# A change to a kernel

A Trainium2 kernel in Tile for eight cores. Each change is traced through the code before it is run; then its result is given, and at the end why.

## The inputs

From the reference program:

~~~python
D_MODEL = 1024
BATCH = 1
SEQ = 256
DEPTH = 2
HG_HEADS = 4
HG_DK = 128
HG_DV = 128
HG_WIDTH = HG_HEADS * HG_DV
HG_CHUNK = 64
DA_HEADS = 4
DA_HEAD_DIM = 64
DA_V_DIM = 2 * DA_HEAD_DIM
DA_WIDTH = DA_HEADS * DA_V_DIM
Q_BLOCK = 128
D_FF = 2816
N_EXPERTS = 8
TOP_K = 2
D_FF_EXPERT = 3584
N_DENSE = (DEPTH + 1) // 2
N_MOE = DEPTH // 2
ADA_CHUNKS = 6
EPS = 1e-6
IN_SIZES = (HG_HEADS * HG_DK, HG_HEADS * HG_DK, HG_WIDTH, HG_WIDTH,
            DA_HEADS * 2 * DA_HEAD_DIM, DA_HEADS * 2 * DA_HEAD_DIM, DA_WIDTH,
            D_MODEL, D_MODEL)
D_IN = sum(IN_SIZES)
kernel_name = "hybrid_hgrn2_diffattn_moe_adaln"
_drawn_inputs = setup_float32
def setup_float32(seed: int = 0) -> dict:
    key = jax.random.key(0)
    ks = jax.random.split(key, 24)
    f32 = jnp.float32
    D = D_MODEL
    def nrm(k, shape, scale):
        return jax.random.normal(k, shape, f32) * scale
    def gain(k, shape):
        return 1.0 + 0.05 * jax.random.normal(k, shape, f32)
    return {
        "x": nrm(ks[0], (BATCH, SEQ, D), 1.0),
        "c": nrm(ks[1], (BATCH, D), 1.0),
        "ada_w": nrm(ks[2], (DEPTH, D, ADA_CHUNKS * D), 0.5 * D ** -0.5),
        "ada_b": nrm(ks[3], (DEPTH, ADA_CHUNKS * D), 0.02),
        "norm_mix_g": gain(ks[4], (DEPTH, D)),
        "norm_ffn_g": gain(ks[5], (DEPTH, D)),
        "w_in": nrm(ks[6], (DEPTH, D, D_IN), D ** -0.5),
        "hgrn_lb_logits": nrm(ks[7], (DEPTH, HG_HEADS * HG_DK), 0.5),
        "hgrn_norm_g": gain(ks[8], (DEPTH, HG_DV)),
        "da_qnorm_g": gain(ks[9], (DEPTH, DA_HEAD_DIM)),
        "da_knorm_g": gain(ks[10], (DEPTH, DA_HEAD_DIM)),
        "da_lambda": nrm(ks[11], (DEPTH, 4, DA_HEAD_DIM), 0.1),
        "da_subln_g": gain(ks[12], (DEPTH, DA_V_DIM)),
        "w_branch_a": nrm(ks[13], (DEPTH, HG_WIDTH, D), HG_WIDTH ** -0.5),
        "w_branch_b": nrm(ks[14], (DEPTH, DA_WIDTH, D), DA_WIDTH ** -0.5),
        "w_out": nrm(ks[15], (DEPTH, D, D), D ** -0.5),
        "ffn_w1": nrm(ks[16], (N_DENSE, D, D_FF), D ** -0.5),
        "ffn_w3": nrm(ks[17], (N_DENSE, D, D_FF), D ** -0.5),
        "ffn_w2": nrm(ks[18], (N_DENSE, D_FF, D), D_FF ** -0.5),
        "moe_router": nrm(ks[19], (N_MOE, D, N_EXPERTS), D ** -0.5),
        "moe_w1": nrm(ks[20], (N_MOE, N_EXPERTS, D, D_FF_EXPERT), D ** -0.5),
        "moe_w3": nrm(ks[21], (N_MOE, N_EXPERTS, D, D_FF_EXPERT), D ** -0.5),
        "moe_w2": nrm(ks[22], (N_MOE, N_EXPERTS, D_FF_EXPERT, D), D_FF_EXPERT ** -0.5),
    }
def setup_float32(seed=0):
    import zlib
    import numpy as np
    out = dict(_drawn_inputs(seed))
    spreads = {}
    factors = {'hgrn_norm_g': 4.492,
     'da_qnorm_g': 5.262,
     'da_knorm_g': 4.406,
     'da_lambda': 2.669,
     'da_subln_g': 4.607}
    for name, (base, spread) in spreads.items():
        noise = np.random.default_rng([zlib.crc32(name.encode()), seed]).standard_normal(out[name].shape)
        drawn = base * np.exp(spread * noise) if base else spread * noise
        out[name] = __import__('jax').numpy.asarray(drawn.astype(out[name].dtype))
    for name, factor in factors.items():
        out[name] = (out[name] * factor).astype(out[name].dtype)
    return out
def setup_inputs():
    return {k: jnp.asarray(v).astype(jnp.bfloat16) for k, v in setup_float32(0).items()}
~~~

## The kernel

This version passes the check below. Parts that the changes do not touch are left out, as marked.

~~~python
import math
import numpy as np
import ml_dtypes
import concourse.bass as bass
from concourse import mybir
G8 = [list(range(8))]
BF = mybir.dt.bfloat16
FH = mybir.dt.float16
F32 = mybir.dt.float32
I32 = mybir.dt.int32
A = mybir.ActivationFunctionType
O = mybir.AluOpType
X = mybir.AxisListType.X
CORES = ("core_a", "core_b", "hbm")
# ... lines 15 to 21 stand in the diff
    return {
        "ada_w": (None, None, CORES),
        "ada_b": (None, CORES),
        "hgrn_lb_logits": (None, ("core_b", "hbm")),
        "w_branch_a": (None, None, CORES),
        "w_branch_b": (None, None, CORES),
        "w_out": (None, None, CORES),
# ... lines 29 to 32 left out
        "moe_w1": (None, CORES, None, None),
        "moe_w3": (None, CORES, None, None),
# ... lines 35 to 41 stand in the diff
    b[:, 256:384] = np.triu(np.ones((128, 128)), 1)
    b[:, 384:512] = np.arange(1, 129)[None, :]
    s = np.arange(128)[:, None] % 32
    t = np.arange(32)[None, :]
    for i, B in enumerate([32, 16, 8, 4, 2]):
# ... lines 47 to 52 stand in the diff
        slope = 2.0 ** (-8.0 * (r % 4 + 1) / 4)
        q = np.arange(128)[:, None]
        k = np.arange(256)[None, :]
        d0 = q - k[:, :128]
        d1 = q + 128 - k
        per[r, :, 8:136] = np.where(d0 >= 0, -slope * d0, NEG)
        per[r, :, 136:392] = np.where(d1 >= 0, -slope * d1, NEG)
    return b.astype(ml_dtypes.bfloat16), per.astype(ml_dtypes.bfloat16)
def kernel(tc, ins, outs):
    nc = tc.nc
    V, S, P, T = nc.vector, nc.scalar, nc.gpsimd, nc.tensor
    out = outs[0]
    pid = nc.partition_id()
    cb, cper = _tables()
    tb_b = nc.inline_tensor(cb, name="tabb")
    tb_p = nc.inline_tensor(cper, name="tabp")
    with tc.sbuf_pool(name="cst", bufs=1) as cst, \
# ... lines 70 to 72 left out
        def psum(dt=F32):
            return pp.tile([128, 512 if dt == F32 else 1024], dt, name="psb", tag="psb")
        def after(inst, marker):
            if marker is not None:
                tc.add_manual_dep(inst.ins, marker.ins.name, mybir.DependencyInfo(mybir.DependencyClass.Sync, mybir.DependencyReason.DATA),
                                  reason="weight stream pacing")
        acts, pend = [], []
        def order_only(inst, prev):
            tc.add_manual_dep(inst.ins, prev.ins.name, mybir.DependencyInfo(mybir.DependencyClass.NoSync, mybir.DependencyReason.SCHED_ONLY),
                              reason="activation table order")
        def act(*a, **kw):
            inst = S.activation(*a, **kw)
            for p in pend:
                order_only(inst, p)
            acts.append(inst)
            if len(acts) > 3:
                pend.clear()
            return inst
# ... lines 91 to 106 left out
        def kp(ap):
            return ap.rearrange("(k p) c -> p k c", p=128)
        def view(key, n, c, off=0):
            return ring(key)[:, off:off + n * c].rearrange("p (k c) -> p k c", c=c)
        pieces = []
        def piece(key, off, n, c, src, parts=128):
            pieces.append((key, off, n, c, src, parts))
        def add_ada(l):
            src = kp(ins["ada_w"][l])
            for h in range(2):
                piece(f"ada{l}{h}", 0, 4, 768, src[:, 4 * h:4 * h + 4])
        def add_win(l):
            src = kp(ins["w_in"][l])
            base = (pid % 4) * 128 + (pid // 4) * 2048
            for j in (1, 0, 2, 3):
                piece(f"wA{l}", 1024 * j, 8, 128, src[:, :, bass.ds(base + 512 * j, 128)])
            for j in range(2):
                piece(f"wB{l}", 1024 * j, 8, 128, src[:, :, bass.ds(pid * 128 + 3584 + 1024 * j, 128)])
# ... lines 125 to 131 stand in the diff
        piece("f1", 0, 8, 352, kp(ins["ffn_w1"][0]))
        piece("f3", 0, 8, 352, kp(ins["ffn_w3"][0]))
        piece("f2", 0, 2, 1024, kp(ins["ffn_w2"][0, 0:256]))
        piece("f2", 2048, 1, 1024, ins["ffn_w2"][0, 256:352].unsqueeze(1), 96)
# ... lines 136 to 138 left out
        for c in range(7):
            for nm, w in (("g", "moe_w1"), ("u", "moe_w3")):
# ... lines 141 to 147 left out
        def stream(n, marker=None):
            for _ in range(n):
                if ptr[0] >= len(pieces):
                    return
                key, off, k, c, src, parts = pieces[ptr[0]]
                if key not in ring_tiles and len(order) >= RING and order[len(order) - RING] not in consumed:
                    return
                ptr[0] += 1
                dst = view(key, k, c, off)
                if parts < 128:
# ... lines 158 to 191 stand in the diff
        iota1 = cB[:, 384:512]
        maskt = cB[:, 512:704].rearrange("p (l t) -> p l t", t=32)
        abias = cP[:, 8:392]
        onest = cst.tile([128, 128], BF, name="onest")
        P.memset(onest[:], 1.0)
        ones = onest[:]
        onesf = cst.tile([128, 256], F32, name="onesf")
        P.memset(onesf[:], 1.0)
        epst = cst.tile([128, 1], F32, name="epst")
        V.memset(epst[:], EPS)
        idh = cst.tile([128, 128], FH, name="idh")
# ... lines 203 to 274 stand in the diff
                shb = cst.tile([128, 2, 8], FH, name=f"shb{l}")
                V.tensor_copy(shb[:], fv[:, 0:4:3])
                own_t = cst.tile([128, 5, 8], F32, name=f"ownt{l}")
                oh = onehot[:].unsqueeze(1).broadcast_to([128, 2, 8])
                V.tensor_tensor(own_t[:, 0:2], res[:], oh, O.mult)
                V.tensor_tensor(own_t[:, 2:4], fv[:, 2:6:3], oh, O.mult)
                V.tensor_tensor(own_t[:, 4], fv[:, 3], onehot[:], O.mult)
                own = cst.tile([128, 5], F32, name=f"own{l}")
                V.tensor_reduce(own[:], own_t[:], X, O.add)
                return dict(fv=fv, a=res, shb=shb, own=own)
# ... lines 285 to 297 left out
            for t in range(2):
                T.transpose(ps[:, 128 * t:128 * t + 128], xo[:, t], ident)
            V.tensor_copy(xr[:], ps[:, 0:256])
            hT = xe.tile([128, 8, 256], FH, name="hT")
            for k in range(8):
                if k % 4 == 0:
                    ps = psum(dt=FH)
                pv = ps[:].rearrange("p (k t) -> p k t", k=4)
                for t in range(2):
                    T.transpose(pv[:, k % 4, 128 * t:128 * t + 128], xn[:, t, 128 * k:128 * k + 128], idh[:])
                if k % 2:
# ... lines 309 to 314 stand in the diff
            def bcast_rstd(full, tag):
# ... lines 316 to 326 stand in the diff
            def send_x(a_own):
                pay = wk.tile([128, 130], F32, name="pay", tag="pay")
                V.tensor_scalar(pay[:].bitcast(FH)[:, 0:256], xr[:], a_own, None, O.mult)
                sq = wk.tile([128, 256], BF, name="sqx", tag="sqx")
                act(sq[:], xr[:], A.Square)
                ps = psum()
                for t in range(2):
                    T.matmul(ps[:, t:t + 1], sq[:, 128 * t:128 * t + 128], ones[:, 0:1], start=True, stop=True)
                V.tensor_copy(pay[:, 128:130], ps[:, 0:2])
                return gather("x", pay[:])
            def sigmoid(dst, x, bias=None):
                if bias is None:
                    act(dst, x, A.Exp, scale=-1.0)
                else:
                    act(dst, x, A.Exp, scale=-1.0, bias=bias)
                V.tensor_scalar(dst, dst, 1e18, 1.0, O.min, O.add)
# ... lines 343 to 349 stand in the diff
                if R is not None:
                    psb = psum()
                    for j in range(6):
                        for k in range(8):
                            T.matmul(psb[:, j:j + 1], wcol(j)[:, k], bias_sh[:, k:k + 1], start=k == 0, stop=k == 7)
# ... lines 355 to 390 stand in the diff
                mk = None
                for k in range(4):
                    m = T.matmul(psA[:, 0:256], wpa[:, k], oall[:, k], start=k == 0, stop=k == 3)
                    mk = mk or m
# ... lines 395 to 398 left out
                V.tensor_tensor(ya[:, 0], psA[:, 0:256], sg[:, 0], O.mult)
                V.tensor_tensor(ya[:, 1], psB[:, 0:256], sg[:, 1], O.mult)
# ... lines 401 to 407 stand in the diff
                    m = T.matmul(ps[:, 0:256], wo[:, k], yall[:, k], start=k == 0, stop=k == 7)
                    mk = mk or m
                done(f"wB{l}")
                V.scalar_tensor_tensor(xr[:], ps[:, 0:256], AD[l]["own"][:, 2:3], xr[:], O.mult, O.add)
                yield mk
            def head_norm(wk, o, n, lhsT, gain, dst, tag):
                sq = wk.tile([128, 256], BF, name="hsq", tag="hsq" + tag)
                act(sq[:], o, A.Square)
                ps = psum()
                T.matmul(ps[:, 0:256], lhsT, sq[:], start=True, stop=True)
# ... lines 418 to 529 stand in the diff
                vt = wk.tile([128, 2, 128], FH, name="vt_d")
                V.tensor_copy(vt[:], psv[:, 0:256].rearrange("p (t c) -> p t c", t=2))
# ... lines 532 to 535 left out
                for c in range(2):
                    pr = slice(64 * c, 64 * c + 64)
                    ps = psum()
                    T.matmul(ps[:, 0:128], qn[pr, 0:128], kn[pr, 0:128], start=True, stop=True)
                    T.matmul(ps[:, 128:384], qn[pr, 128:256], kn[pr, :], start=True, stop=True)
                    V.tensor_tensor(sc[:, c], ps[:, 0:384], abias, O.add)
                    for i in range(2):
                        cr = slice(128 * i, 128 + 256 * i)
# ... lines 544 to 547 left out
                V.reciprocal(rl[:], lsum[:])
                V.tensor_scalar(rl[:, 2:4], rl[:, 2:4], nlam[:, l:l + 1], None, O.mult)
                w = wk.tile([128, 384], FH, name="wda")
                for i in range(2):
                    cr = slice(128 * i, 128 + 256 * i)
                    V.tensor_scalar(pe[:, 1, cr], pe[:, 1, cr], rl[:, 2 + i:3 + i], None, O.mult)
                    V.scalar_tensor_tensor(w[:, cr], pe[:, 0, cr], rl[:, i:i + 1], pe[:, 1, cr], O.mult, O.add)
                psw = psum(dt=FH)
                for i in range(3):
# ... lines 557 to 568 stand in the diff
                rs = wk.tile([128, 256], F32, name="hrso")
                rstd_from(rs[:], ps[:, 0:256], 128)
                V.tensor_tensor(op[:], og[:], rs[:], O.mult)
            mx0 = mixer(0, hT, None, None)
            mk = next(mx0)
            stream(9, mk)
            mk = next(mx0)
            xes.__exit__(None, None, None)
            stream(1, mk)
# ... lines 578 to 584 stand in the diff
            psb = psum()
            for i in range(2):
# ... lines 587 to 593 left out
            Rf = bcast_rstd(xa32, "f")
            with tc.sbuf_pool(name="ffp", bufs=1, reuse_waits="tile") as wf:
                table(SET_SILU)
                hid = wf.tile([128, 3, 256], BF, name="hid")
                mk = None
                for j in range(3):
                    c = cw[j]
                    tt = wf.tile([128, 2, 256], F32, name="ftt", tag=f"ftt{j}")
                    for i in range(2):
                        ps = psum()
                        for k in range(8):
                            m = T.matmul(ps[0:c, 0:256], fw(i)[:, k, 128 * j:128 * j + c], xa[:, k, 0:256], start=k == 0, stop=k == 7)
                            mk = mk or m
# ... lines 607 to 614 left out
                for d in range(8):
# ... lines 616 to 621 left out
                    else:
                        act(fo[:, d], ps[:, 0:256], A.Copy)
# ... lines 624 to 626 left out
                fr = gather("f", fo[:], rearrange="R p S f -> S p R f")
            ps = psum()
            mk = None
            for r in range(8):
                m = T.matmul(ps[:, 0:256], ident, fr[:, r], start=r == 0, stop=r == 7)
                mk = mk or m
# ... lines 633 to 639 stand in the diff
            mk = next(mx1)
            stream(1, mk)
            mk = next(mx1)
            stream(1, mk)
            pay = wk.tile([128, 154], F32, name="payr")
            xa2 = wk.tile([128, 256], FH, name="xa2")
            V.tensor_scalar(xa2[:], xr[:], AD1["own"][:, 1:2], None, O.mult)
            sq = wk.tile([128, 256], BF, name="sqx", tag="sqx")
            act(sq[:], xr[:], A.Square)
            shr = wk.tile([128, 128], FH, name="shr")
            V.tensor_copy(shr[:], AD1["own"][:, 4:5].broadcast_to([128, 128]))
            pst = psum(dt=FH)
            for t in range(2):
                T.transpose(pst[:, 128 * t:128 * t + 128], xa2[:, 128 * t:128 * t + 128], idh[:])
            psl = psum()
            T.matmul(psl[:, 18:26], shr[:], rt[:], start=True, stop=True)
            for t in range(2):
                T.matmul(psl[:, 9 * t:9 * t + 8], xa2[:, 128 * t:128 * t + 128], rt[:], start=True, stop=True)
                T.matmul(psl[:, 9 * t + 8:9 * t + 9], sq[:, 128 * t:128 * t + 128], ones[:, 0:1], start=True, stop=True)
# ... lines 659 to 665 stand in the diff
                rv = red[:, 0:18].rearrange("p (t c) -> p t c", c=9)
                rstd = wm.tile([128, 2], F32, name="mrstd")
                rstd_from(rstd[:], rv[:, :, 8], 1024)
                lg = wm.tile([128, 2, 8], F32, name="lg")
                for t in range(2):
                    V.scalar_tensor_tensor(lg[:, t], rv[:, t, 0:8], rstd[:, t:t + 1], red[:, 18:26], O.mult, O.add)
# ... lines 672 to 702 left out
                def select(dst, P_):
                    mk = None
                    for h in range(2):
                        ps = psum()
                        for k in range(4):
                            for t in range(2):
                                m = T.matmul(ps[:, 128 * k:128 * k + 128], rx[:, 4 * h + k, 128 * t:128 * t + 128], P_[:, t], start=t == 0, stop=t == 1)
                                mk = mk or m
# ... lines 711 to 713 left out
                mk = select(hE, Psel)
# ... lines 715 to 767 left out
                for t in range(2):
                    T.transpose(ps[:, 128 * t:128 * t + 128], xr[:, 128 * t:128 * t + 128], cF[:])
                g2r = wm.tile([128, 128], F32, name="g2r")
                V.tensor_copy(g2r[:], AD1["own"][:, 3:4].broadcast_to([128, 128]))
                T.matmul(ps[:, 256:384], g2r[:], cF[:], start=True, stop=True)
                V.tensor_copy(xtok[:], ps[:, 0:384].rearrange("p (a c) -> p a c", a=3))
                ps = psum()
                for r in range(8):
                    T.matmul(ps[:, 0:256], ident, mr[:, r].rearrange("p t c -> p (t c)"), start=r == 0, stop=r == 7)
                zf = wm.tile([128, 2, 128], F32, name="zf")
                zb = wm.tile([128, 2, 128], BF, name="zb")
# ... lines 779 to 785 stand in the diff
        P2 = wo.tile([128, 2, 128], FH, name="P2")
        for t in range(2):
            V.tensor_scalar(P2[:, t], iota1, pm[:, 2 + t:3 + t], rstd[:, t:t + 1], O.is_equal, O.mult)
        h2 = wo.tile([128, 8, 128], FH, name="h2")
# ... lines 790 to 817 left out
~~~

## The check

Each version is built for the chip and then run in the instruction-level simulator with its race detector on. The run must end, and the outputs must be finite and agree with the reference within bounds. A version can fail by a data race, a semaphore race, a deadlock, NaN or inf, wrong values, a read of memory that it has not written, or a refusal by the build. The simulator fills memory that was never written with NaN and refuses most reads of bytes that still belong to an earlier tile. Tile gives a tile its slot at its first write; tiles of one tag take their slots in the order in which the code first writes them, while other ready work may be reordered; a deadlock over slots is found when the kernel is built.

## Change 1, to the kernel above

~~~diff
--- before.py
+++ after.py
@@ -15,7 +15,7 @@
 EPS = 1e-6
 NEG = -1e30
 LV = [256, 128, 64, 32, 16, 8, 4, 2]
-RING = 13
+RING = 15
 SET_LN = "natural_log_exp_and_others"
 SET_SILU = "silu_and_others"
 def input_shard_spec():
@@ -35,7 +35,7 @@
         "moe_w2": (None, CORES, None, None),
     }
 def _tables():
-    b = np.zeros((128, 704), np.float32)
+    b = np.zeros((128, 708), np.float32)
     b[:, 0:128] = np.eye(128)
     b[0:64, 128:192] = 1.0
     b[64:128, 192:256] = 1.0
@@ -47,6 +47,7 @@
         h = B // 2
         b[:, 512 + 32 * i:544 + 32 * i] = (s // B == t // B) & (s % B < h) & (t % B >= h)
     b[:, 672:704] = s == t
+    b[:, 704:708] = np.arange(128)[:, None] // 32 == np.arange(4)[None, :]
     per = np.zeros((8, 128, 8 + 384), np.float32)
     for r in range(8):
         per[r, :, r] = 1.0
@@ -125,7 +126,7 @@
         def add_out(l):
             piece(f"wB{l}", 2048, 4, 128, kp(ins["w_branch_a"][l]))
             piece(f"wB{l}", 2560, 4, 128, kp(ins["w_branch_b"][l]))
-            piece(f"wB{l}", 3072, 8, 128, kp(ins["w_out"][l]))
+            piece(f"wB{l}", 3072, 8, 128, ins["w_out"][l].rearrange("(p k) c -> p k c", k=8))
         add_ada(0)
         add_win(0)
         add_out(0)
@@ -158,34 +159,39 @@
                     dst = dst[0:parts]
                 after(nc.sync.dma_start(out=dst, in_=src), marker)
         table(SET_LN)
+        crow = cst.tile([8, 128], BF, name="crow")
         rows = cst.tile([128, 128], BF, name="rows")
         V.memset(rows[:], 0.0)
-        cB = cst.tile([128, 704], BF, name="cB")
+        cB = cst.tile([128, 708], BF, name="cB")
         cP = cst.tile([128, 392], BF, name="cP")
-        nc.scalar.dma_start(out=rows[0:8, :], in_=ins["c"][0].rearrange("(k p) -> k p", p=128))
+        nc.sync.dma_start(out=crow[:], in_=ins["c"][0].rearrange("(k p) -> k p", p=128))
         nc.scalar.dma_start(out=cB[:], in_=tb_b[:, :])
-        stream(2)
+        stream(1)
+        R_AB, R_NM, R_NF, R_HG, R_SL, R_LB, R_QN, R_KN, R_LV = 8, 20, 36, 52, 54, 56, 58, 60, 62
+        nc.scalar.dma_start(out=rows[8:20, :], in_=ins["ada_b"].rearrange("l (j p) -> (l j) p", p=128))
+        nc.scalar.dma_start(out=rows[20:36, :], in_=ins["norm_mix_g"].rearrange("l (j p) -> (l j) p", p=128))
+        nc.scalar.dma_start(out=rows[36:52, :], in_=ins["norm_ffn_g"].rearrange("l (j p) -> (l j) p", p=128))
+        stream(1)
         xes = tc.sbuf_pool(name="entry", bufs=1)
         xe = xes.__enter__()
         xt = xe.tile([128, 2, 1024], BF, name="xt")
         nc.sync.dma_start(out=xt[:], in_=ins["x"][0].rearrange("(t p) d -> p t d", p=128))
-        R_AB, R_NM, R_NF, R_HG, R_SL, R_LB, R_QN, R_KN, R_LV = 8, 20, 36, 52, 54, 56, 58, 60, 62
-        nc.scalar.dma_start(out=rows[8:20, :], in_=ins["ada_b"].rearrange("l (j p) -> (l j) p", p=128))
-        nc.scalar.dma_start(out=rows[20:36, :], in_=ins["norm_mix_g"].rearrange("l (j p) -> (l j) p", p=128))
-        nc.scalar.dma_start(out=rows[36:52, :], in_=ins["norm_ffn_g"].rearrange("l (j p) -> (l j) p", p=128))
-        nc.scalar.dma_start(out=rows[52:54, :], in_=ins["hgrn_norm_g"][:, :])
-        nc.scalar.dma_start(out=rows[54:56, :], in_=ins["da_subln_g"][:, :])
-        nc.scalar.dma_start(out=rows[56:58, :], in_=ins["hgrn_lb_logits"][:, :])
-        for hh in range(2):
-            nc.scalar.dma_start(out=rows[58:60, 64 * hh:64 * hh + 64], in_=ins["da_qnorm_g"][:, :])
-            nc.scalar.dma_start(out=rows[60:62, 64 * hh:64 * hh + 64], in_=ins["da_knorm_g"][:, :])
-        nc.scalar.dma_start(out=rows[62:70, 0:64], in_=ins["da_lambda"].rearrange("l a d -> (l a) d"))
+        xo = xe.tile([128, 2, 128], BF, name="xo")
+        nc.scalar.dma_start(out=cP[:], in_=tb_p[bass.ds(pid, 1)].rearrange("o p c -> (o p) c"))
+        stream(4)
+        rows2 = cst.tile([128, 128], BF, name="rows2")
+        P.memset(rows2[:], 0.0)
+        nc.scalar.dma_start(out=rows2[52:54, :], in_=ins["hgrn_norm_g"][:, :])
+        nc.scalar.dma_start(out=rows2[54:56, :], in_=ins["da_subln_g"][:, :])
+        nc.scalar.dma_start(out=rows2[56:58, :], in_=ins["hgrn_lb_logits"][:, :])
+        for R_, nm in ((R_QN, "da_qnorm_g"), (R_KN, "da_knorm_g")):
+            nc.scalar.dma_start(out=rows2[R_:R_ + 2, :].rearrange("l (h d) -> l h d", h=2),
+                                in_=ins[nm][:, :].unsqueeze(1).broadcast_to([2, 2, 64]))
+        nc.scalar.dma_start(out=rows2[62:70, 0:64], in_=ins["da_lambda"].rearrange("l a d -> (l a) d"))
         rt = cst.tile([128, 8], BF, name="rt")
         nc.scalar.dma_start(out=rt[:], in_=ins["moe_router"][0])
-        nc.sync.dma_start(out=cP[:], in_=tb_p[bass.ds(pid, 1)].rearrange("o p c -> (o p) c"))
-        xo = xe.tile([128, 2, 128], BF, name="xo")
+        stream(2)
         nc.sync.dma_start(out=xo[:], in_=ins["x"][0].rearrange("(t p) d -> p t d", p=128)[:, :, bass.ds(pid * 128, 128)])
-        stream(6)
         ident = cB[:, 0:128]
         bones = cB[:, 128:256]
         triu = cB[:, 256:384]
@@ -203,72 +209,57 @@
         V.tensor_copy(idh[:], ident)
         cF = cst.tile([128, 128], F32, name="cF")
         P.tensor_copy(cF[:], ident)
+        vec = cst.tile([128, 128], F32, name="vec")
+        ps = psum(dt=BF)
+        T.transpose(ps[:, 0:8], crow[:], ident[0:8, 0:8])
+        tmp = cst.tile([128, 4, 8], F32, name="cst_tmp")
+        V.tensor_copy(tmp[:, 3], ps[:, 0:8])
+        act(tmp[:, 0], tmp[:, 3], A.Exp, scale=-1.0)
+        V.tensor_scalar(tmp[:, 1], tmp[:, 0], 1e18, 1.0, O.min, O.add)
+        V.reciprocal(tmp[:, 2], tmp[:, 1])
+        cs = cst.tile([128, 8], FH, name="cs")
+        V.tensor_tensor(cs[:], tmp[:, 3], tmp[:, 2], O.mult)
         ps = psum(dt=BF)
         T.transpose(ps[:, 0:128], rows[:], ident)
-        vec = cst.tile([128, 128], F32, name="vec")
-        V.tensor_copy(vec[:], ps[:, 0:128])
-        tmp = cst.tile([128, 4, 8], F32, name="cst_tmp")
-        act(tmp[:, 0], vec[:, 0:8], A.Exp, scale=-1.0)
-        V.tensor_scalar(tmp[:, 1], tmp[:, 0], 1.0, None, O.add)
-        V.reciprocal(tmp[:, 2], tmp[:, 1])
-        cs = cst.tile([128, 8], FH, name="cs")
-        V.tensor_tensor(cs[:], vec[:, 0:8], tmp[:, 2], O.mult)
+        V.tensor_copy(vec[:, 8:52], ps[:, 8:52])
         onehot = cst.tile([128, 8], F32, name="onehot")
         V.tensor_copy(onehot[:], cP[:, 0:8])
-        lvv = vec[:, R_LV:R_LV + 8].rearrange("p (l b) -> p l b", b=2)
-        lamp = cst.tile([128, 4], F32, name="lamp")
-        V.tensor_tensor(lamp[:], lvv[:, :, 0], lvv[:, :, 1], O.mult)
-        lampb = cst.tile([128, 2, 4], BF, name="lampb")
-        V.tensor_copy(lampb[:, 0], lamp[:])
-        V.tensor_tensor(lampb[:, 1], lamp[:], lampb[:, 0], O.subtract)
-        ps = psum()
-        for i in range(2):
-            T.matmul(ps[:, 0:4], ones, lampb[:, i], start=i == 0, stop=i == 1)
-        lams = cst.tile([128, 4], F32, name="lams")
-        act(lams[:], ps[:, 0:4], A.Exp)
-        nlam = cst.tile([128, 2], F32, name="nlam")
-        lam_init = [0.8 - 0.6 * math.exp(-0.3 * l) for l in range(2)]
-        gq = cst.tile([128, 2], F32, name="gq")
-        gsl = cst.tile([128, 2], F32, name="gsl")
-        V.tensor_scalar(gq[:], vec[:, R_QN:R_QN + 2], 0.125, None, O.mult)
-        for l in range(2):
-            V.tensor_tensor(nlam[:, l:l + 1], lams[:, 2 * l + 1:2 * l + 2], lams[:, 2 * l:2 * l + 1], O.subtract)
-            V.tensor_scalar(nlam[:, l:l + 1], nlam[:, l:l + 1], -lam_init[l], None, O.add)
-            V.tensor_scalar(gsl[:, l:l + 1], vec[:, R_SL + l:R_SL + l + 1], 1.0 - lam_init[l], None, O.mult)
-        lb = cst.tile([128, 4], F32, name="lb")
-        V.tensor_tensor(lb[:, 0:1], vec[:, R_LB:R_LB + 1], vec[:, R_LB + 1:R_LB + 2], O.subtract)
-        act(lb[:, 1:2], lb[:, 0:1], A.Exp)
-        V.tensor_scalar(lb[:, 1:2], lb[:, 1:2], 1.0, None, O.add)
-        V.reciprocal(lb[:, 2:3], lb[:, 1:2])
-        V.tensor_scalar(lb[:, 3:4], lb[:, 2:3], -1.0, 1.0, O.mult, O.add)
         agt = {}
         for n, sh, dt in (("ada0", [128, 8, 6], F32), ("ada1", [128, 8, 6], F32), ("o", [128, 8, 256], FH), ("y", [128, 8, 256], FH),
-                          ("x", [128, 8, 130], F32), ("f", [128, 8, 256], BF), ("r", [128, 8, 154], F32),
-                          ("m", [128, 8, 2, 128], BF), ("z", [128, 2, 1024], BF)):
+                          ("x", [128, 8, 154], F32), ("f", [128, 8, 256], BF)):
             agt[n] = wk.tile(sh, dt, name="ag_" + n)
+        agv = {n: agt[n][:] for n in ("ada0", "ada1", "o", "y", "f")}
+        agv["x"] = agt["x"][:, :, 0:130]
+        agv["r"] = agt["x"][:]
+        agv["m"] = agt["f"][:].rearrange("p r (t c) -> p r t c", t=2)
+        agv["z"] = agt["o"][:].bitcast(BF).rearrange("p r f -> p (r f)").rearrange("p (t d) -> p t d", t=2)
         nsem = 13
         with tc.collective(replica_groups=G8, shared_outs=[t[:] for t in agt.values()], sems=nsem) as cc:
             sem_i = [0]
-            def gather(name, src, repeat="R p f -> S p R f", rearrange=None):
+            def gather(name, src, repeat="R p f -> S p R f", rearrange=None, sizes=None):
                 sem = cc.sems[sem_i[0]]
                 sem_i[0] += 1
-                dst = agt[name]
+                dst = agv[name]
                 if rearrange:
-                    inc = cc.remote_dma_broadcast_einops(dst[:], src, remote_sem=sem, rearrange=rearrange)
+                    inc = cc.remote_dma_broadcast_einops(dst, src, remote_sem=sem, rearrange=rearrange)
                 else:
-                    inc = cc.remote_dma_broadcast_einops(dst[:], src, remote_sem=sem, repeat=repeat)
-                cc.wait_inc(sem, inc, acquire=[dst[:]])
+                    inc = cc.remote_dma_broadcast_einops(dst, src, remote_sem=sem, repeat=repeat, sizes=sizes)
+                cc.wait_inc(sem, inc, acquire=[dst])
                 return dst
             def ada_layer(l):
                 ps = psum()
-                for j in range(6):
-                    for k in range(8):
-                        T.matmul(ps[:, j:j + 1], view(f"ada{l}{k // 4}", 4, 768)[:, k % 4, 128 * j:128 * j + 128], cs[:, k:k + 1], start=k == 0, stop=k == 7)
+                for h in range(2):
+                    for j in range(6):
+                        for k in range(4):
+                            T.matmul(ps[:, 6 * h + j:6 * h + j + 1], view(f"ada{l}{h}", 4, 768)[:, k, 128 * j:128 * j + 128],
+                                     cs[:, 4 * h + k:4 * h + k + 1], start=k == 0, stop=k == 3)
                 done(f"ada{l}0", f"ada{l}1")
                 mine = wk.tile([128, 6], F32, name="ada_m", tag=f"ada_m{l}")
-                V.tensor_tensor(mine[:], ps[:, 0:6], vec[:, R_AB + 6 * l:R_AB + 6 * l + 6], O.add)
+                adb = wk.tile([128, 6], F32, name="ada_b", tag=f"ada_b{l}")
+                V.tensor_tensor(adb[:], ps[:, 0:6], vec[:, R_AB + 6 * l:R_AB + 6 * l + 6], O.add)
+                V.tensor_tensor(mine[:], ps[:, 6:12], adb[:], O.add)
                 full = gather(f"ada{l}", mine[:])
-                fv = full[:].rearrange("p r j -> p (r j)").rearrange("p (c k) -> p c k", k=8)
+                fv = full.rearrange("p r j -> p (r j)").rearrange("p (c k) -> p c k", k=8)
                 res = cst.tile([128, 2, 8], F32, name=f"adaA{l}")
                 V.scalar_tensor_tensor(res[:, 0], fv[:, 1], 1.0, vec[:, R_NM + 8 * l:R_NM + 8 * l + 8], O.add, O.mult)
                 V.scalar_tensor_tensor(res[:, 1], fv[:, 4], 1.0, vec[:, R_NF + 8 * l:R_NF + 8 * l + 8], O.add, O.mult)
@@ -309,6 +300,37 @@
                     act(hT[:, k], pv[:, k % 4], A.Identity, scale=AD0["a"][:, 0, k:k + 1], bias=AD0["fv"][:, 0, k:k + 1])
                 else:
                     V.tensor_scalar(hT[:, k], pv[:, k % 4], AD0["a"][:, 0, k:k + 1], AD0["fv"][:, 0, k:k + 1], O.mult, O.add)
+            ps = psum(dt=BF)
+            T.transpose(ps[:, 0:128], rows2[:], ident)
+            V.tensor_copy(vec[:, 52:128], ps[:, 52:128])
+            lvv = vec[:, R_LV:R_LV + 8].rearrange("p (l b) -> p l b", b=2)
+            lamp = cst.tile([128, 4], F32, name="lamp")
+            V.tensor_tensor(lamp[:], lvv[:, :, 0], lvv[:, :, 1], O.mult)
+            lampb = cst.tile([128, 2, 4], BF, name="lampb")
+            V.tensor_copy(lampb[:, 0], lamp[:])
+            V.tensor_tensor(lampb[:, 1], lamp[:], lampb[:, 0], O.subtract)
+            ps = psum()
+            for i in range(2):
+                T.matmul(ps[:, 0:4], ones, lampb[:, i], start=i == 0, stop=i == 1)
+            lams = cst.tile([128, 4], F32, name="lams")
+            act(lams[:], ps[:, 0:4], A.Exp)
+            nlam = cst.tile([128, 2], F32, name="nlam")
+            lam_init = [0.8 - 0.6 * math.exp(-0.3 * l) for l in range(2)]
+            gq = cst.tile([128, 2], F32, name="gq")
+            gsl = cst.tile([128, 2], F32, name="gsl")
+            V.tensor_scalar(gq[:], vec[:, R_QN:R_QN + 2], 0.125, None, O.mult)
+            for l in range(2):
+                V.tensor_tensor(nlam[:, l:l + 1], lams[:, 2 * l + 1:2 * l + 2], lams[:, 2 * l:2 * l + 1], O.subtract)
+                V.tensor_scalar(nlam[:, l:l + 1], nlam[:, l:l + 1], -lam_init[l], None, O.add)
+                V.tensor_scalar(gsl[:, l:l + 1], vec[:, R_SL + l:R_SL + l + 1], 1.0 - lam_init[l], None, O.mult)
+            lb = cst.tile([128, 4], F32, name="lb")
+            V.tensor_tensor(lb[:, 0:1], vec[:, R_LB:R_LB + 1], vec[:, R_LB + 1:R_LB + 2], O.subtract)
+            act(lb[:, 1:2], lb[:, 0:1], A.Exp)
+            V.tensor_scalar(lb[:, 1:2], lb[:, 1:2], 1.0, None, O.add)
+            V.reciprocal(lb[:, 2:3], lb[:, 1:2])
+            V.tensor_scalar(lb[:, 3:4], lb[:, 2:3], -1.0, 1.0, O.mult, O.add)
+            lnp = cst.tile([128, 1], F32, name="lnp")
+            act(lnp[:], lb[:, 3:4], A.Ln)
             def rstd_from(dst, src, n):
                 act(dst, src, A.Ln, scale=1.0 / n, bias=epst[:])
                 return act(dst, dst, A.Exp, scale=-0.5)
@@ -316,11 +338,11 @@
                 tot = wk.tile([128, 2], F32, name="tot", tag="tot" + tag)
                 V.tensor_reduce(tot[:], full[:, :, 128:130].rearrange("p r t -> p t r"), X, O.add)
                 rstd_from(tot[:], tot[:], 1024)
-                rep = wk.tile([128, 2, 128], F32, name="rep", tag="rep")
+                rep = wk.tile([128, 2, 128], FH, name="rep", tag="rep")
                 V.tensor_copy(rep[:], tot[:].unsqueeze(2).broadcast_to([128, 2, 128]))
                 ps = psum()
                 for t in range(2):
-                    T.matmul(ps[:, 128 * t:128 * t + 128], rep[:, t], cF[:], start=True, stop=True)
+                    T.matmul(ps[:, 128 * t:128 * t + 128], rep[:, t], idh[:], start=True, stop=True)
                 R = wk.tile([128, 256], F32, name="R", tag="R")
                 act(R[:], ps[:, 0:256], A.Copy)
                 return R
@@ -343,7 +365,11 @@
                 act(dst, dst, A.Ln)
                 act(dst, dst, A.Exp, scale=-1.0)
             def mixer(l, hsrc, R, bias_sh):
-                pj = wk.tile([128, 6, 256], F32, name="pj", tag="pj")
+                pj = wk.tile([128, 2, 256], F32, name="pj", tag="pj")
+                qk = wk.tile([128, 2, 256], FH, name="qk", tag="qk")
+                vb = wk.tile([128, 256], FH, name="vb", tag="vb")
+                gt = wk.tile([128, 2, 256], F32, name="gt", tag="gt")
+                dst = [qk[:, 1], pj[:, 0], vb[:], pj[:, 1], gt[:, 0], gt[:, 1]]
                 bias = None
                 def wcol(j):
                     return view(f"wA{l}", 8, 128, 1024 * j) if j < 4 else view(f"wB{l}", 8, 128, 1024 * (j - 4))
@@ -355,36 +381,41 @@
                     bias = wk.tile([128, 6], F32, name="pbias")
                     V.tensor_copy(bias[:], psb[:, 0:6])
                     R = R()
-                def block(j):
+                def block_mm(j):
                     ps = psum()
                     first = None
                     for k in range(8):
                         m = T.matmul(ps[:, 0:256], wcol(j)[:, k], hsrc[:, k, 0:256], start=k == 0, stop=k == 7)
                         first = first or m
+                    return ps, first
+                def block_ev(j, ps):
                     if R is None:
-                        act(pj[:, j], ps[:, 0:256], A.Copy)
+                        act(dst[j], ps[:, 0:256], A.Copy)
                     else:
-                        V.tensor_tensor(pj[:, j], ps[:, 0:256], R[:], O.mult)
-                        act(pj[:, j], pj[:, j], A.Identity, bias=bias[:, j:j + 1])
-                    return first
-                mk = block(1)
-                block(0)
-                block(2)
-                block(3)
+                        t = wk.tile([128, 256], F32, name="evt", tag=f"evt{j % 2}")
+                        V.tensor_tensor(t[:], ps[:, 0:256], R[:], O.mult)
+                        act(dst[j], t[:], A.Identity, bias=bias[:, j:j + 1])
+                mk = None
+                for j in (1, 0, 2, 3):
+                    ps, m = block_mm(j)
+                    block_ev(j, ps)
+                    mk = mk or m
                 done(f"wA{l}")
+                ps4 = block_mm(4)[0]
+                ps5 = block_mm(5)[0]
                 op = wk.tile([128, 256], FH, name="op", tag="op")
                 yield mk
                 with tc.If(pid < 4) as cmp:
                     with tc.sbuf_pool(name=f"hgp{l}", bufs=1, reuse_waits="tile") as ph:
-                        hg_body(l, pj, op, ph)
+                        hg_body(l, pj, qk, vb, op, ph)
                 with cmp.Else():
                     with tc.sbuf_pool(name=f"dap{l}", bufs=1, reuse_waits="tile") as ph:
-                        da_body(l, pj, op, ph)
+                        da_body(l, pj, qk, vb, op, ph)
                 oall = gather("o", op[:])
-                block(4)
-                block(5)
+                block_ev(4, ps4)
+                block_ev(5, ps5)
                 sg = wk.tile([128, 2, 256], F32, name="sg", tag="sg")
-                sigmoid(sg[:], pj[:, 4:6])
+                sigmoid(sg[:], gt[:])
                 wpa = view(f"wB{l}", 8, 128, 2048)
                 wo = view(f"wB{l}", 8, 128, 3072)
                 psA = psum()
@@ -401,7 +432,7 @@
                 yb = wk.tile([128, 256], FH, name="yb", tag="yb")
                 V.tensor_tensor(yb[:], ya[:, 0], ya[:, 1], O.add)
                 yield mk
-                yall = gather("y", yb[:])
+                yall = gather("y", yb[:], repeat="R (a b) f -> S (R a) b f", sizes={"b": 8})
                 ps = psum()
                 mk = None
                 for k in range(8):
@@ -418,112 +449,115 @@
                 rs = wk.tile([128, 256], F32, name="hrs", tag="hrs" + tag)
                 rstd_from(rs[:], ps[:, 0:256], n)
                 V.scalar_tensor_tensor(dst, o, gain, rs[:], O.mult, O.mult)
-            def hg_body(l, pj, op, wk):
-                q, z, vi, g = pj[:, 0], pj[:, 1], pj[:, 2], pj[:, 3]
+                return ps
+            def hg_body(l, pj, qk, vb, op, wk):
+                z, g = pj[:, 0], pj[:, 1]
                 a = wk.tile([128, 4, 256], F32, name="hga")
                 na, e, ln, ls = a[:, 0], a[:, 1], a[:, 2], a[:, 3]
                 V.scalar_tensor_tensor(na, z, -1.0, z, O.mult, O.min)
                 act(e, na, A.Exp)
                 act(ln, e, A.Ln, bias=1.0)
                 V.scalar_tensor_tensor(ls, z, 0.0, ln, O.min, O.subtract)
-                kt = wk.tile([128, 256], F32, name="hgk")
+                kd = wk.tile([128, 256], F32, name="hgkd")
                 f = wk.tile([128, 256], F32, name="hgf")
+                b2 = wk.tile([128, 2, 256], F32, name="hgb")
                 act(f[:], ls, A.Exp)
-                P.tensor_tensor(kt[:], ls, z, O.subtract)
-                act(kt[:], kt[:], A.Exp)
-                if l == 1:
+                if l == 0:
+                    V.tensor_tensor_scan(b2[:, 1], onesf[:], ls, 0.0, O.mult, O.add)
+                    V.tensor_tensor(kd[:], ls, z, O.subtract)
+                    act(qk[:, 0], kd[:], A.Exp)
+                else:
+                    V.tensor_tensor(kd[:], ls, z, O.subtract)
                     V.tensor_scalar(f[:], f[:], lb[:, 3:4], lb[:, 2:3], O.mult, O.add)
                     V.tensor_scalar(f[:], f[:], 1e-18, None, O.max)
                     act(ls, f[:], A.Ln)
-                    V.tensor_scalar(kt[:], kt[:], lb[:, 3:4], None, O.mult)
-                b = wk.tile([128, 256], F32, name="hgb")
-                V.tensor_tensor_scan(b[:], onesf[:], ls, 0.0, O.mult, O.add)
+                    act(qk[:, 0], kd[:], A.Exp, bias=lnp[:])
+                    V.tensor_tensor_scan(b2[:, 1], onesf[:], ls, 0.0, O.mult, O.add)
+                V.tensor_scalar(b2[:, 0], b2[:, 1], -1.0, None, O.mult)
+                D = wk.tile([128, 7, 256], F32, name="hgD")
+                F = wk.tile([128, 7, 256], FH, name="hgF")
                 Wl = wk.tile([128, 8, 256], FH, name="hgW")
-                D = wk.tile([128, 7, 256], F32, name="hgD")
-                qk = wk.tile([128, 2, 256], FH, name="hgqk")
-                act(qk[:, 0], q, A.Copy)
-                act(qk[:, 1], kt[:], A.Copy)
-                for i, B in enumerate(LV[:7]):
-                    h = B // 2
-                    n = 256 // B
-                    bv = b[:].rearrange("p (n b) -> p n b", b=B)
-                    dv = D[:, i].rearrange("p (n b) -> p n b", b=B)
-                    wv = Wl[:, i].rearrange("p (n b) -> p n b", b=B)
-                    qv = q.rearrange("p (n b) -> p n b", b=B)
-                    kv = kt[:].rearrange("p (n b) -> p n b", b=B)
-                    V.tensor_tensor(dv, bv, bv[:, :, h - 1:h].broadcast_to([128, n, B]), O.subtract)
-                    act(dv[:, :, 0:h], dv[:, :, 0:h], A.Exp, scale=-1.0)
-                    act(dv[:, :, h:B], dv[:, :, h:B], A.Exp)
-                    V.tensor_tensor(wv[:, :, h:B], dv[:, :, h:B], qv[:, :, h:B], O.mult)
-                    P.tensor_tensor(wv[:, :, 0:h], dv[:, :, 0:h], kv[:, :, 0:h], O.mult)
-                P.tensor_tensor(Wl[:, 7], f[:], q, O.mult)
+                def halves(tile, h, mid):
+                    n = 128 // h
+                    if mid:
+                        return bass.AP(tile[:].tensor, h - 1, [[512, 128], [2 * h, n], [256, 2], [0, h]])
+                    return bass.AP(tile[:].tensor, 0, [[512, 128], [2 * h, n], [256 + h, 2], [1, h]])
+                def lv(t, i, h):
+                    return t[:, i].rearrange("p (n a b) -> p n a b", a=2, b=h)
+                hs = [B // 2 for B in LV]
+                for i in range(7):
+                    (P if i >= 5 else V).tensor_tensor(lv(D, i, hs[i]), halves(b2, hs[i], False), halves(b2, hs[i], True), O.subtract)
+                    if i in (0, 2, 4, 6):
+                        i0 = max(i - 1, 0)
+                        act(F[:, i0:i + 1], D[:, i0:i + 1], A.Exp)
+                        for m in range(i0, i + 1):
+                            V.tensor_tensor(lv(Wl, m, hs[m]), lv(F, m, hs[m]), halves(qk, hs[m], False), O.mult)
+                P.tensor_tensor(Wl[:, 7], f[:], qk[:, 1], O.mult)
                 STt = wk.tile([128, 384], FH, name="hgST")
                 P.memset(STt[:], 0.0)
+                psv = psum(dt=FH)
+                for t in range(2):
+                    T.transpose(psv[:, 128 * t:128 * t + 128], vb[:, 128 * t:128 * t + 128], idh[:])
+                vt = wk.tile([128, 2, 128], FH, name="vt_h")
+                V.tensor_copy(vt[:], psv[:, 0:256].rearrange("p (t c) -> p t c", t=2))
                 psS = psum()
-                T.matmul(psS[:, 128:256], Wl[:, 0, 0:128], Wl[:, 0, 128:256], start=True, stop=True)
-                psS2 = psum()
+                T.matmul(psS[:, 0:128], Wl[:, 0, 0:128], Wl[:, 0, 128:256], start=True, stop=True)
+                act(STt[:, 128:256], psS[:, 0:128], A.Copy)
                 for t in range(2):
                     o0 = 128 * t
-                    T.matmul(psS2[0:64, 64 * t:64 * t + 64], Wl[:, 1, o0:o0 + 64], Wl[:, 1, o0 + 64:o0 + 128], start=True, stop=True)
-                psS3 = psum()
+                    T.matmul(psS[0:64, 128 + 64 * t:192 + 64 * t], Wl[:, 1, o0:o0 + 64], Wl[:, 1, o0 + 64:o0 + 128], start=True, stop=True)
                 for t in range(2):
                     for hh in range(2):
                         o0 = 128 * t + 64 * hh
-                        T.matmul(psS3[64 * hh:64 * hh + 32, 32 * t:32 * t + 32], Wl[:, 2, o0:o0 + 32], Wl[:, 2, o0 + 32:o0 + 64], start=True, stop=True)
+                        T.matmul(psS[64 * hh:64 * hh + 32, 256 + 32 * t:288 + 32 * t], Wl[:, 2, o0:o0 + 32], Wl[:, 2, o0 + 32:o0 + 64], start=True, stop=True)
+                Sv = STt[:].rearrange("p (a c) -> p a c", a=3)[:, 0:3:2]
+                act(Sv[0:64, :, 64:128], psS[0:64, 128:256].rearrange("p (a c) -> p a c", a=2), A.Copy)
+                for hh in range(2):
+                    act(Sv[64 * hh:64 * hh + 32, :, 64 * hh + 32:64 * hh + 64],
+                        psS[64 * hh:64 * hh + 32, 256:320].rearrange("p (a c) -> p a c", a=2), A.Copy)
                 psG = psum()
                 Gv = psG[:, 0:384].rearrange("p (l t c) -> p l t c", l=6, t=2)
-                for i in (5, 4, 0, 1, 2, 3):
+                for i in (5, 0, 1, 2, 3, 4):
                     for j in range(8):
                         pr = slice(32 * (j % 4), 32 * (j % 4) + 32)
                         cr = slice(32 * j, 32 * j + 32)
                         if i == 5:
-                            lh, rh = qk[:, 1, cr], qk[:, 0, cr]
+                            lh, rh = qk[:, 0, cr], qk[:, 1, cr]
                         elif i == 4:
-                            lh, rh = qk[:, 1, cr], Wl[:, 7, cr]
+                            lh, rh = qk[:, 0, cr], Wl[:, 7, cr]
                         else:
                             lh, rh = Wl[:, 3 + i, cr], Wl[:, 3 + i, cr]
                         T.matmul(Gv[pr, i, j // 4], lh, rh, start=True, stop=True, tile_position=(0, 32 * (j % 4)))
                 Gm = wk.tile([128, 6, 2, 32], F32, name="hgG")
                 V.tensor_tensor(Gm[:], Gv, maskt.unsqueeze(2).broadcast_to([128, 6, 2, 32]), O.mult)
-                Gr = wk.tile([128, 2, 32], F32, name="hgGr")
-                V.tensor_reduce(Gr[:], Gm[:].rearrange("p l t c -> p t c l"), X, O.add)
-                act(STt[:, 128:256], psS[:, 128:256], A.Copy)
-                Sv = STt[:].rearrange("p (a c) -> p a c", a=3)[:, 0:3:2]
-                act(Sv[0:64, :, 64:128], psS2[0:64, 0:128].rearrange("p (a c) -> p a c", a=2), A.Copy)
-                for hh in range(2):
-                    act(Sv[64 * hh:64 * hh + 32, :, 64 * hh + 32:64 * hh + 64],
-                                 psS3[64 * hh:64 * hh + 32, 0:64].rearrange("p (a c) -> p a c", a=2), A.Copy)
-                for j in range(4):
-                    V.tensor_copy(Sv[32 * j:32 * j + 32, :, 32 * j:32 * j + 32], Gr[32 * j:32 * j + 32])
-                vb = wk.tile([128, 256], FH, name="vb_h")
-                P.tensor_copy(vb[:], vi)
-                psv = psum(dt=FH)
-                for t in range(2):
-                    T.transpose(psv[:, 128 * t:128 * t + 128], vb[:, 128 * t:128 * t + 128], idh[:])
-                vt = wk.tile([128, 2, 128], FH, name="vt_h")
-                act(vt[:], psv[:, 0:256].rearrange("p (t c) -> p t c", t=2), A.Copy)
+                Gr = wk.tile([128, 2, 32], FH, name="hgGr")
+                with nc.allow_low_precision(reason="the masks are disjoint: one term of each sum is not zero"):
+                    V.tensor_reduce(Gr[:], Gm[:].rearrange("p l t c -> p t c l"), X, O.add)
+                Sd = wk.tile([128, 2, 128], FH, name="hgSd")
+                V.tensor_tensor(Sd[:].rearrange("p t (j c) -> p t j c", c=32), Gr[:].unsqueeze(2).broadcast_to([128, 2, 4, 32]),
+                                cB[:, 704:708].unsqueeze(1).unsqueeze(3).broadcast_to([128, 2, 4, 32]), O.mult)
                 gs = wk.tile([128, 256], F32, name="gs_h")
                 sigmoid(gs[:], g)
                 P.tensor_tensor(gs[:], gs[:], g, O.mult)
                 pso = psum()
                 T.matmul(pso[:, 0:256], vt[:, 0], STt[:, 0:256], start=True, stop=False)
-                T.matmul(pso[:, 128:256], vt[:, 1], STt[:, 256:384], start=False, stop=True)
+                T.matmul(pso[:, 128:256], vt[:, 1], STt[:, 256:384], start=False, stop=False)
+                for t in range(2):
+                    T.matmul(pso[:, 128 * t:128 * t + 128], vt[:, t], Sd[:, t], start=False, stop=t == 1)
                 sq = wk.tile([128, 256], BF, name="hsqh")
                 act(sq[:], pso[:, 0:256], A.Square)
                 og = wk.tile([128, 256], F32, name="og_h")
                 V.scalar_tensor_tensor(og[:], pso[:, 0:256], vec[:, R_HG + l:R_HG + l + 1], gs[:], O.mult, O.mult)
-                ps = psum()
+                ps = psS
                 T.matmul(ps[:, 0:256], ones, sq[:], start=True, stop=True)
                 rs = wk.tile([128, 256], F32, name="hrsh")
                 rstd_from(rs[:], ps[:, 0:256], 128)
                 V.tensor_tensor(op[:], og[:], rs[:], O.mult)
-            def da_body(l, pj, op, wk):
+            def da_body(l, pj, qk, vb, op, wk):
                 qn = wk.tile([128, 256], FH, name="qn")
                 kn = wk.tile([128, 256], FH, name="kn")
-                head_norm(wk, pj[:, 1], 64, bones, vec[:, R_KN + l:R_KN + l + 1], kn[:], "k")
-                head_norm(wk, pj[:, 0], 64, bones, gq[:, l:l + 1], qn[:], "q")
-                vb = wk.tile([128, 256], FH, name="vb_d")
-                P.tensor_copy(vb[:], pj[:, 2])
+                psk = head_norm(wk, pj[:, 0], 64, bones, vec[:, R_KN + l:R_KN + l + 1], kn[:], "k")
+                psq = head_norm(wk, qk[:, 1], 64, bones, gq[:, l:l + 1], qn[:], "q")
                 psv = psum(dt=FH)
                 for t in range(2):
                     T.transpose(psv[:, 128 * t:128 * t + 128], vb[:, 128 * t:128 * t + 128], idh[:])
@@ -557,12 +591,12 @@
                     T.transpose(psw[:, 128 * i:128 * i + 128], w[:, 128 * i:128 * i + 128], idh[:])
                 wT = wk.tile([128, 384], FH, name="wT")
                 V.tensor_copy(wT[:], psw[:, 0:384])
-                pso = psum()
+                pso = psk
                 T.matmul(pso[:, 0:256], vt[:, 0], wT[:, 0:256], start=True, stop=False)
                 T.matmul(pso[:, 128:256], vt[:, 1], wT[:, 256:384], start=False, stop=True)
                 sq = wk.tile([128, 256], BF, name="hsqo")
                 act(sq[:], pso[:, 0:256], A.Square)
-                ps = psum()
+                ps = psq
                 T.matmul(ps[:, 0:256], ones, sq[:], start=True, stop=True)
                 og = wk.tile([128, 256], F32, name="og_d")
                 V.tensor_scalar(og[:], pso[:, 0:256], gsl[:, l:l + 1], None, O.mult)
@@ -578,7 +612,7 @@
             mk = next(mx0)
             stream(1, mk)
             xa32 = send_x(AD0["own"][:, 1:2])
-            xa = xa32[:].bitcast(FH)
+            xa = agt["x"][:].bitcast(FH)
             cw = [128, 128, 96]
             def fw(i):
                 return view(("f1", "f3")[i], 8, 352)
@@ -633,7 +667,7 @@
             V.scalar_tensor_tensor(xr[:], ps[:, 0:256], AD0["own"][:, 3:4], xr[:], O.mult, O.add)
             stream(4, mk)
             xa32 = send_x(AD1["own"][:, 0:1])
-            xa = xa32[:].bitcast(FH)
+            xa = agt["x"][:].bitcast(FH)
             mx1 = mixer(1, xa, lambda: bcast_rstd(xa32, "m"), AD1["shb"][:, 0])
             mk = next(mx1)
             stream(9, mk)
@@ -659,7 +693,7 @@
             act(pay[:].bitcast(FH)[:, 0:256], pst[:, 0:256], A.Copy)
             V.tensor_copy(pay[:, 128:154], psl[:, 0:26])
             rf = gather("r", pay[:])
-            rx = rf[:].bitcast(FH)
+            rx = rf.bitcast(FH)
             with tc.sbuf_pool(name="moe", bufs=1, reuse_waits="tile") as wm:
                 red = wm.tile([128, 26], F32, name="red")
                 V.tensor_reduce(red[:], rf[:, :, 128:154].rearrange("p r c -> p c r"), X, O.add)
@@ -779,7 +813,7 @@
                 V.tensor_tensor(zf[:], ps[:, 0:256].rearrange("p (t c) -> p t c", t=2), xtok[:, 2:3].broadcast_to([128, 2, 128]), O.mult)
                 V.tensor_tensor(zb[:], zf[:], xtok[:, 0:2], O.add)
                 za = gather("z", zb[:], repeat="R p t c -> S p t (R c)")
-                nc.sync.dma_start(out=out[0].rearrange("(t p) d -> p t d", p=128), in_=za[:])
+                nc.sync.dma_start(out=out[0].rearrange("(t p) d -> p t d", p=128), in_=za)
 def overflow(tc, nc, ins, wm, psum, pm, rstd, rr, iota1, select, ptrans, yov):
     V, S, T = nc.vector, nc.scalar, nc.tensor
     with tc.sbuf_pool(name="ovf", bufs=1, reuse_waits="tile") as wo:
~~~

### Trace

**Step 1. Hunks in order.**
- `RING` 13→15; table 704→708 columns (four quadrant-mask columns).
- `w_out` rows regrouped `(p k)`; prologue DMAs reordered, `rows` split into `crow`, `rows`, `rows2`.
- `vec` filled in two parts, lambda/`lb` arithmetic moved later, `lnp` added.
- `agt` loses `r`, `m`, `z`; `agv` views alias `x`, `f`, `o`; `gather` gains `sizes`.
- `ada_layer` splits its contraction into 12 PSUM columns.
- `rep` becomes fp16; `pj` splits into `pj`, `qk`, `vb`, `gt`; blocks 4 and 5 multiply before the `If`.
- `hg_body` is rewritten with hand-built APs, one `psS` bank and `Sd`; `da_body` reuses `psk`, `psq`.
- `xa`, `rx` and `za` use the new views.

**Step 2. Do the pieces still arrive?** Prologue calls are 1+1+4+2 = 8, formerly 2+6 = 8. Pieces 1–8 are ada00, ada01, four `wA0`, two `wB0`. `block_mm(4)` and `(5)` of layer 0 read `wB0` columns 0–2047, which are pieces 7 and 8. For layer 1, `psb` already reads `wcol(4)` and `wcol(5)` before the first yield, so those bytes had to be present there before. A larger `RING` makes `order[len(order) - RING] not in consumed` return less often. The ring's allocation is left out.

**Step 3. Who writes `vec`?** `V.tensor_copy(vec[:, 8:52], ...)` covers ada_b 8–19, mix 20–35 and ffn 36–51, all that `ada_layer` reads. `vec[:, 52:128]` is written before `mixer` uses 52–61. Columns 0–7 are unwritten; their old readers now use `tmp[:, 3]`, copied from the `crow` transpose (8 partitions, `ident[0:8, 0:8]`, output [128,8], an even bf16 count).
`rows2` is fully memset before its DMAs. For `R_QN` the destination is rows 58:60 seen as [2,2,64], with source [2,1,64] broadcast to the same. Rows 62:70 hold zeros in columns 64:128, so the lambda sum is unchanged.

**Step 4. Ada accumulation.** h=0 writes columns 0–5, h=1 columns 6–11, each a finished group of four matmuls. By the Trainium skill's PSUM page a `first_mm` clears bits over the bank, not data; no other group is open, so finished columns survive. `adb` then `mine` each take one PSUM and one SBUF input. `cs[:, 4h+k]` pairs with piece h, row block k. This closes.

**Step 5. Does the y layout match `w_out`?** Core R, partition 8a+b, goes to partition 16R+a, slot b. Feature index is 128R+8a+b = 8(16R+a)+b. The weight's `(p k)` with k=8 puts row 8p+k at partition p, slot k. R=0,a=0,b=1: row 1 on both. R=3,a=5,b=2: row 426, p=53, k=2. R=7,a=15,b=7: row 1023, p=127, k=7. Equal.
The DMA page warns of an SBUF pattern whose later dimension steps partitions. Source `(a b)` is adjacent and in order, so [128,256] expresses it; the destination is 16 partitions, each with 8×256 elements. The lowering itself is not printed and cannot be charged as a fault.

**Step 6. Can a remote write into an aliased buffer overtake a reader on another core?** `r` lands in `agt["x"]`. Its sender has `xr` from `yall`, thus every core's `yb`. A core's `yb` needs `sg` (blocks 4, 5), and the gathered `o`, which contains its own `op` (blocks 0–3); so all `xa` reads are finished, the `tot` reduction too, through `R`.
`m` lands in `agt["f"]`: `fr` reads feed `xr`, then the second `x` gather, which every `m` sender has received before `r`. `z` lands in `agt["o"]`: `oall` reads feed `yb`, also before `r`. Sizes: x 154≥130; f 8×256 = 8×2×128; o 2048 elements = 2×1024 at two bytes. `r` overwrites all 154 columns before they are read. Twelve gathers use 12 of the 13 semaphores.

**Step 7. PSUM slots with `ps4` and `ps5` held.** Hg writes psv, psS, psG, pso: four. Da's printed lines write psk, psq, psv, two scores, psw: six, then reuse psk and psq. With two held, the da arm alone makes eight, the bank count. Blocks 1, 0, 2, 3 are evacuated before the `If`. The pool's `bufs` is left out, but within one arm eight simultaneous slots is not exceeded physically. `pso = psk` follows `rstd_from`'s read of it through tile dependencies.

**Step 8. Hand-built APs.** `b2` and `qk` are [128,2,256], row 512 elements, matching `[512, 128]`. Level h=128: n=1; a=0 reads 0..127, a=1 reads 384..511. Middle h=16: n=8, last index 7·32+256+16+15 = 511. h=2: n=64, last 63·4+258+1 = 511. Mid: a=0 reads −b at h−1, a=1 reads +b there. Differences are b_mid−b_j and b_j−b_mid; b decreases, so both are ≤0 and `Exp` stays in (0,1]. No step leaves the row.
Three free dimensions also appear in the unchanged `Gm` multiply. On `qk`, a=0 takes k (row 0, written by `act`) and a=1 takes q (row 1, written by block 0). Exponent groups are {0},{1,2},{3,4},{5,6}; D5 and D6 come from P, in SBUF only.

**Step 9. Layer 1 gate.** k = (1−lb)·exp(kd) = exp(kd+`lnp`), with `lnp` = ln(`lb[:,3]`), positive argument. `ls` is rewritten before the scan. The values agree.

**Step 10. `psS` and the output sum.** Columns 0:128, 128:256 and 256:320 are disjoint, and each matmul is its own group. The `act` between them shares the bank, so Tile serializes that pair. Reads stay on written areas: [0:64,128:256] and two 32-row strips.
`Gr` is complete: each j writes its quadrant for six levels and t=j//4. `Sd[p,t,32j+c]` keeps `Gr` only where p//32=j, the block formerly copied into `Sv`; STt's diagonal blocks stay zero from the memset. In `pso` only the first matmul starts, across 0:256; the others add. `stop` missing on 0:128 was already so, and the PSUM page says `last_mm` has no effect.

**Step 11. Remaining dtypes and queues.** `rep` and `idh` are both fp16; rstd near 1 loses about 2⁻¹¹. In `da_body`, `pj[:, 0]` is k, `qk[:, 1]` is q, and `vb` is v, as blocks 1, 0, 2 write. `qk[:, 0]` is unread there. `cP` moves to the scalar queue before `onehot`. The fp16 reduce is under `allow_low_precision`, with disjoint masks.

**Step 12. Space.** Two more ring slots add roughly 16 KiB if a slot holds `wB`'s 4096 two-byte elements. Removing r, m, z frees 13120 bytes, less 768 for x. The total cannot be formed from the printed lines, so this stays a residual risk.

**Step 13. Weighing.** No fault follows from the printed lines. The riskiest new access is the remote `r` write over `xa`, closed by `yall = gather("y", ...)`, whose sender needs every block. Residual doubts are space and the einops lowering. Forecast: a pass.

Verdict before the run: it passes the check (chance of passing: 77 in 100).

### Result

The version passed the check.

## Why change 1 passed

A near version failed with a data race:

~~~text
concourse.bass_interp.WorkerRaceCondition: Worker process crashed during simulation: 1 (exit code 1), 2 (exit code 1), 3 (exit code 1), 4 (exit code 1)
[cut]
~~~

From that version to this one:

~~~diff
--- before.py
+++ after.py
@@ -36,5 +36,5 @@
     }
 def _tables():
-    b = np.zeros((128, 704), np.float32)
+    b = np.zeros((128, 708), np.float32)
     b[:, 0:128] = np.eye(128)
     b[0:64, 128:192] = 1.0
@@ -48,4 +48,5 @@
         b[:, 512 + 32 * i:544 + 32 * i] = (s // B == t // B) & (s % B < h) & (t % B >= h)
     b[:, 672:704] = s == t
+    b[:, 704:708] = np.arange(128)[:, None] // 32 == np.arange(4)[None, :]
     per = np.zeros((8, 128, 8 + 384), np.float32)
     for r in range(8):
@@ -162,5 +163,5 @@
         rows = cst.tile([128, 128], BF, name="rows")
         V.memset(rows[:], 0.0)
-        cB = cst.tile([128, 704], BF, name="cB")
+        cB = cst.tile([128, 708], BF, name="cB")
         cP = cst.tile([128, 392], BF, name="cP")
         nc.sync.dma_start(out=crow[:], in_=ins["c"][0].rearrange("(k p) -> k p", p=128))
@@ -533,4 +534,7 @@
                 with nc.allow_low_precision(reason="the masks are disjoint: one term of each sum is not zero"):
                     V.tensor_reduce(Gr[:], Gm[:].rearrange("p l t c -> p t c l"), X, O.add)
+                Sd = wk.tile([128, 2, 128], FH, name="hgSd")
+                V.tensor_tensor(Sd[:].rearrange("p t (j c) -> p t j c", c=32), Gr[:].unsqueeze(2).broadcast_to([128, 2, 4, 32]),
+                                cB[:, 704:708].unsqueeze(1).unsqueeze(3).broadcast_to([128, 2, 4, 32]), O.mult)
                 gs = wk.tile([128, 256], F32, name="gs_h")
                 sigmoid(gs[:], g)
@@ -539,7 +543,6 @@
                 T.matmul(pso[:, 0:256], vt[:, 0], STt[:, 0:256], start=True, stop=False)
                 T.matmul(pso[:, 128:256], vt[:, 1], STt[:, 256:384], start=False, stop=False)
-                for j in range(8):
-                    pr = slice(32 * (j % 4), 32 * (j % 4) + 32)
-                    T.matmul(pso[:, 32 * j:32 * j + 32], vt[pr, j // 4], Gr[pr, j // 4], start=False, stop=j == 7, tile_position=(32 * (j % 4), 0))
+                for t in range(2):
+                    T.matmul(pso[:, 128 * t:128 * t + 128], vt[:, t], Sd[:, t], start=False, stop=t == 1)
                 sq = wk.tile([128, 256], BF, name="hsqh")
                 act(sq[:], pso[:, 0:256], A.Square)
~~~

The place that could most easily have broken is the sum in `pso`. The near version ran eight matmuls with `tile_position=(32 * (j % 4), 0)`: four row tiles, each contracting 32 partitions and writing all 128 output partitions of one PSUM bank, at columns `32 * j`.

The deciding rule is on the Trainium skill's PSUM page: different row tiles may not access one bank at the same time, and software must order them. Tile gives two TensorE instructions queue order only, which is not enough across row tiles. Disjoint columns do not help, because the rule is by bank.

The message lists workers 1 to 4 and is cut; it does not say which cores those are, and it names no pair of accesses. The diff carries the cause: its only differences are the mask table and these lines of `hg_body`, and the accesses it removes are the row-tiled matmuls. Which two of them collided is not shown.

Here `Sd[:, t]` spreads `Gr` over 128 columns, masked by `cB[:, 704:708]` so that column block j keeps only quadrant j. `T.matmul(pso[:, 128 * t:128 * t + 128], vt[:, t], Sd[:, t], ...)` then contracts all 128 rows with no row tile. Off-quadrant terms are zero, so the sum is the same. In the same body, the `psG` matmuls use `(0, 32 * (j % 4))`, which are column tiles, and the page allows those in one bank.

On a chip. No chip run of this version is shown, and a pass in the simulator leaves that open.

The trace in hindsight. The forecast was right. Step 10 came nearest: it showed that `Sd` holds the same diagonal blocks and that `pso` accumulates after one start. It never asked which row tiles write that bank, so the risk the near version exposes went unexamined, as did the column tiles of `psG`. Steps 6 and 13 overstate one chain: on cores with `pid >= 4` the printed lines of `da_body` read `pj[:, 0]`, `qk[:, 1]` and `vb` but not `pj[:, 1]`, so `op` there does not depend on block 3 and the data chain to `yall` does not cover that block's reads of `xa`. Those reads are covered by order on the TensorE queue, where matmuls complete in program order, if block 3 is issued ahead of blocks 4 and 5 as the code writes it. The other steps were not shown false. The recounts hold: 8 prologue pieces, 12 gathers (11 printed, and `m` in left-out lines) on 12 of the 13 semaphores, 13120 bytes freed, 768 added. Step 12 rested on left-out pool lines and step 5 on unprinted einops lowering; the pass settles both for build and simulator. Step 7 rested on a left-out `bufs`, which the pass also settles.

To carry over. When small matmuls are folded into one PSUM accumulation, list the row tile of each writer of the bank: row tiles of one tiling mode that differ need ordering beyond the TensorE queue where they write the same 32-partition quadrant of the bank, even on disjoint columns, while a full-row contraction with a masked operand avoids them.
